# A change to a kernel

A Trainium2 kernel in Tile for eight cores. Each change is traced through the code before it is run; then its result is given, and at the end why.

## The inputs

From the reference program:

~~~python
D_MODEL = 1024
BATCH = 1
SEQ = 1024
DEPTH = 1
GLA_HEADS = 4
GLA_DK = D_MODEL // 2
GLA_DV = D_MODEL
GLA_HK = GLA_DK // GLA_HEADS
GLA_HV = GLA_DV // GLA_HEADS
GLA_RANK = 16
GLA_TAU = 16.0
GLA_CHUNK = 64
SB_HEADS = 8
SB_WIDTH = D_MODEL
SB_HD = SB_WIDTH // SB_HEADS
SB_BLOCK = 128
N_BRANCH = 2
EPS = 1e-6
SPLIT_SIZES = [GLA_DK, GLA_DK, GLA_DV, GLA_DV, GLA_RANK,
               SB_WIDTH, SB_WIDTH, SB_WIDTH, SB_WIDTH, N_BRANCH * D_MODEL]
SPLIT_IDX = [int(v) for v in np.cumsum(SPLIT_SIZES)[:-1]]
IN_COLS = int(sum(SPLIT_SIZES))
kernel_name = "gla_stickbreaking_gated_hybrid"
_drawn_inputs = setup_float32
def setup_float32(seed: int = 0) -> dict:
    key = jax.random.key(0)
    ks = jax.random.split(key, 12)
    f = jnp.float32
    x = jax.random.normal(ks[0], (BATCH, SEQ, D_MODEL), f)
    norm_g = 1.0 + 0.02 * jax.random.normal(ks[1], (D_MODEL,), f)
    w_in = jax.random.normal(ks[2], (D_MODEL, IN_COLS), f) * D_MODEL ** -0.5
    w_dec_up = jax.random.normal(ks[3], (GLA_RANK, GLA_DK), f) * GLA_RANK ** -0.5
    b_dec = 0.1 * jax.random.normal(ks[4], (GLA_DK,), f)
    gla_norm_g = 1.0 + 0.02 * jax.random.normal(ks[5], (GLA_HV,), f)
    w_pa = jax.random.normal(ks[6], (GLA_DV, D_MODEL), f) * GLA_DV ** -0.5
    w_pb = jax.random.normal(ks[7], (SB_WIDTH, D_MODEL), f) * SB_WIDTH ** -0.5
    b_gate = 0.01 * jax.random.normal(ks[8], (N_BRANCH * D_MODEL,), f)
    w_o = jax.random.normal(ks[9], (D_MODEL, D_MODEL), f) * D_MODEL ** -0.5
    final_g = 1.0 + 0.02 * jax.random.normal(ks[10], (D_MODEL,), f)
    return {"x": x, "norm_g": norm_g, "w_in": w_in, "w_dec_up": w_dec_up, "b_dec": b_dec,
            "gla_norm_g": gla_norm_g, "w_pa": w_pa, "w_pb": w_pb, "b_gate": b_gate,
            "w_o": w_o, "final_g": final_g}
def setup_float32(seed=0):
    import zlib
    import numpy as np
    out = dict(_drawn_inputs(seed))
    spreads = {}
    factors = {'norm_g': 3.724, 'b_dec': 4.247, 'gla_norm_g': 23.771, 'b_gate': 27.805, 'final_g': 8.518}
    for name, (base, spread) in spreads.items():
        noise = np.random.default_rng([zlib.crc32(name.encode()), seed]).standard_normal(out[name].shape)
        drawn = base * np.exp(spread * noise) if base else spread * noise
        out[name] = __import__('jax').numpy.asarray(drawn.astype(out[name].dtype))
    for name, factor in factors.items():
        out[name] = (out[name] * factor).astype(out[name].dtype)
    return out
def setup_inputs():
    return {k: jnp.asarray(v).astype(jnp.bfloat16) for k, v in setup_float32(0).items()}
~~~

## The kernel

This version passes the check below. Parts that the changes do not touch are left out, as marked.

~~~python
import contextlib
import math
import numpy as np
import concourse.bass as bass
import concourse.tile as tile
from concourse import mybir
from concourse.libnrt import PhysicalAddress, get_dma_mask_from_physical, logical_to_physical_core_id
AF = mybir.ActivationFunctionType
ALU = mybir.AluOpType
BF = mybir.dt.bfloat16
F32 = mybir.dt.float32
EPS = 1e-6
GROUPS = [list(range(8))]
def input_shard_spec():
    return {}
def rev(ap):
    dims = [list(d) for d in ap.ap]
    step, n = dims[-1]
    dims[-1] = [-step, n]
    return bass.AP(ap.tensor, ap.offset + step * (n - 1), dims)
def engines_for(src, dsts, n):
    used = {}
    load = [0] * 16
    order = sorted(dsts, key=lambda d: bin(get_dma_mask_from_physical(src, d)).count("1"))
    for d in order:
        legal = [e for e in range(16) if get_dma_mask_from_physical(src, d) >> e & 1]
        pick = sorted(legal, key=lambda e: (load[e], e))[:n]
        for e in pick:
            load[e] += 1
        used[d] = sum(1 << e for e in pick)
    return used
def kernel(tc, ins, outs):
    nc = tc.nc
# ... lines 34 to 42 stand in the diff
    def wcols(start, n):
        return w_in[:, bass.ds(start, n)].rearrange("(k p) c -> p k c", p=128)
    with (
        tc.sbuf_pool(name="const", bufs=1) as cp,
        tc.sbuf_pool(name="work", bufs=2) as wk,
# ... lines 48 to 54 stand in the diff
        wsg = cp.tile([128, 8, 128], BF, name="wsg", tag="wsg")
        wgx = cp.tile([128, 8, 128], BF, name="wgx", tag="wgx")
        wgg = cp.tile([128, 8, 128], BF, name="wgg", tag="wgg")
        wn = cp.tile([128, 8, 256], BF, name="wn")
        wrk = cp.tile([128, 8, 16], BF, name="wrk")
        wma = cp.tile([128, 8, 1024], BF, name="wma", tag="wma")
# ... lines 61 to 111 stand in the diff
        neghalf = cp.tile([128, 8], F32, name="neghalf")
        epsb = cp.tile([128, 1], F32, name="epsb")
# ... lines 114 to 156 stand in the diff
                accs.append(sqs[0])
                return
            an = wk.tile([128, 1024], BF, name="acc", tag="A", bufs=2)
            nc.vector.tensor_tensor(out=an[:], in0=accs[-1][:], in1=sqs[k][:], op=ALU.add)
            accs.append(an)
        qT = cp.tile([128, 1024], BF, name="qT")
        kT = cp.tile([128, 1024], BF, name="kT")
        for k in range(8):
            sq = wk.tile([128, 1024], BF, name="sq", tag=("sm", "PB")[k % 2])
            nc.scalar.activation(out=sq[:], in_=xall[:, k, :], func=AF.Square)
            sqs.append(sq)
# ... lines 168 to 193 stand in the diff
        nc.gpsimd.tensor_scalar(out=nbdec[:], in0=bdec[:], scalar1=-1.0, scalar2=None, op0=ALU.mult)
# ... lines 195 to 270 stand in the diff
        gngf = cp.tile([128, 1], F32, name="gngf")
# ... lines 272 to 277 stand in the diff
                base = arm.logical - rank
                items = items_of(rank)
                if not items:
                    continue
                phys = [logical_to_physical_core_id(base + d, arm.node_id_4, trn_type="TRN2") for d, _, _ in items]
                masks = engines_for(int(arm) % 128, phys, n)
                sm_ = sem(rank) if callable(sem) else sem
                trs = []
                for (d, o, i), ph in zip(items, phys):
                    pa = PhysicalAddress.from_phys(ph, node_id=arm.node_id_4)
                    trs.append(bass.RemoteDMATransfer(
                        dma_engine_mask=masks[ph], src=bass.Src(i),
                        dst=bass.Dst(o, rid=pa.rid, pnc=pa.pnc, write_sem=sm_.sem)))
                cc.remote_dma_fused(trs)
        send(s_gx, lambda r: [(r & 6, gx2[:, r & 1, :], gx[:]), (r | 1, gx2[:, r & 1, :], gx[:])], 8)
        cc.wait_inc(s_gx, 16, acquire=[gx2[:]], expected_ns=2500)
        def hold(t, after):
            nc.gpsimd.tensor_copy(t, after)
        hold(wma[0:1, 2, 0:1], gx[0:1, 1023:1024])
        for h in range(1, 4):
            big(wma, wm_a, h)
        for h in range(4):
            big(wmb, wm_b, h)
        for h in range(4):
            big(wpa, ins["w_pa"], h)
        sgg = cp.tile([128, 1024], BF, name="sgg")
        ssg = cp.tile([128, 1024], BF, name="ssg")
        def gate_gl(p, g):
            gl = wk.tile([128, 512], BF, name="gl", tag="gl")
            nc.vector.tensor_tensor(out=gl[:], in0=p[:], in1=rbc[:, g * 512:(g + 1) * 512], op=ALU.mult)
            return gl
        def gate_sig(gl):
            sgt = wk.tile([128, 512], BF, name="sgt", tag="sgt")
            nc.scalar.activation(out=sgt[:], in_=gl[:], func=AF.Sigmoid)
            return sgt
        def gate_mul(dst, g, gl, sgt):
            nc.gpsimd.tensor_tensor(out=dst[:, g * 512:(g + 1) * 512], in0=gl[:], in1=sgt[:], op=ALU.mult)
        fillers = []
        def fill(cols):
            while fillers and (cols > 0 or fillers[0][0] == 0):
                c, f = fillers.pop(0)
                f()
                cols -= c
        def fill_gate(w, dst, g):
            box = []
            def one(k):
                if k == 0:
                    box.append(mm_ps())
                nc.tensor.matmul(box[0][:], lhsT=w[:, k, :], rhs=u[:, k, g * 512:(g + 1) * 512],
                                 start=(k == 0), stop=(k == 7))
            def done():
                gl = gate_gl(box[0], g)
                gate_mul(dst, g, gl, gate_sig(gl))
            fillers.extend((512, lambda k=k: one(k)) for k in range(8))
            fillers.append((0, done))
        def fill_rows(w, rhs, q, done):
            box = []
            def one(c):
                if c == 0:
                    box.append(mm_ps())
                blk = (q * 4 + c) & 7
                for k in range(8):
                    nc.tensor.matmul(box[0][:, c * 128:(c + 1) * 128], lhsT=w[:, k, blk * 128:(blk + 1) * 128],
                                     rhs=rhs[:, k, :], start=(k == 0), stop=(k == 7))
            fillers.extend((1024, lambda c=c: one(c)) for c in range(4))
            fillers.append((0, lambda: done(box[0], q)))
        osb = cp.tile([128, 8, 128], BF, name="osb")
        sbst = {}
        PBs = [wk.tile([128, 1025], F32, name="PB", tag="PB") for _ in range(2)]
        for t in PBs:
            nc.gpsimd.memset(t[:, 1024:1025], 1.0)
        def sb_z(i):
            L = (i + 1) * 128
            il = slice(i * 128, (i + 1) * 128)
            sm = wk.tile([128, 1024], F32, name="sm", tag="sm")
            for c0 in range(0, L, 512):
                c1 = min(L, c0 + 512)
                z = tile_ps("z", 2)
                d0 = min(c1, L - 128)
                if d0 > c0:
                    nc.tensor.matmul(z[:, 0:d0 - c0], lhsT=qT[:, il], rhs=kT[:, c0:d0], start=True, stop=True)
                if c1 == L:
                    nc.tensor.matmul(z[:, L - 128 - c0:L - c0], lhsT=qT[:, il], rhs=kT[:, L - 128:L], start=True, stop=False)
                    nc.tensor.matmul(z[:, L - 128 - c0:L - c0], lhsT=ident[:], rhs=zmask[:], start=False, stop=True)
                nc.scalar.activation(out=sm[:, c0:c1], in_=z[:, 0:c1 - c0], func=AF.Sigmoid, scale=rq[:, 1, i:i + 1])
            sbst[i] = sm
        def sb_scan(i):
            L = (i + 1) * 128
            sm = sbst[i]
            nc.vector.tensor_tensor_scan(out=rev(PBs[i % 2][:, 1024 - L:1024]), data0=rev(sm[:, 0:L]), data1=rev(sm[:, 0:L]),
                                         initial=1.0, op0=ALU.mult, op1=ALU.bypass)
        def sb_a(i, m):
            L = (i + 1) * 128
            PB = PBs[i % 2]
            A = wk.tile([128, 1024], BF, name="A", tag="A")
            if m:
                nc.gpsimd.tensor_tensor(out=A[:, L - m:L], in0=PB[:, 1025 - m:1025], in1=PB[:, 1024 - m:1024], op=ALU.subtract)
            if L > m:
                nc.vector.tensor_tensor(out=A[:, 0:L - m], in0=PB[:, 1025 - L:1025 - m], in1=PB[:, 1024 - L:1024 - m], op=ALU.subtract)
            sbst[i] = A
        def sb_t(i):
            A = sbst[i]
            ta = ps.tile([128, 8, 128], BF, tag="gg" if i in (1, 3) else "tp", bufs=2 if i in (1, 3) else 1, name="tp")
            for j in range(i + 1):
                nc.tensor.transpose(ta[:, j, :], A[:, j * 128:(j + 1) * 128], ident[:])
            AT = wk.tile([128, 8, 128], BF, name="AT")
            nc.scalar.activation(out=AT[:, 0:i + 1, :], in_=ta[:, 0:i + 1, :], func=AF.Copy)
            sbst[i] = AT
        ob = {}
        def sb_av(i):
            AT = sbst[i]
            if i % 4 == 3:
                ob[i // 4] = tile_ps("o", 1) if i > 3 else gg_ps()
            po = ob[i // 4]
            c = (i % 4) * 128
            for j in range(i + 1):
                nc.tensor.matmul(po[:, c:c + 128], lhsT=nat[:, j, 0:128], rhs=AT[:, j, :], start=(j == 0), stop=(j == i))
        def sb_o(h):
            nc.vector.tensor_tensor(out=osb[:, h * 4:h * 4 + 4, :], in0=ob[h][:, 0:512].rearrange("p (a t) -> p a t", a=4),
                                    in1=ssg[:, h * 512:(h + 1) * 512].rearrange("p (a t) -> p a t", a=4), op=ALU.mult)
        kt = cp.tile([128, 8, 2, 64], BF, name="kt")
        q2 = cp.tile([128, 8, 2, 64], BF, name="q2")
        kd = cp.tile([128, 8, 2, 64], BF, name="kd")
        qe, ke = gx2[:, 0, :], gx2[:, 1, :]
        ke4 = ke.rearrange("p (a c b) -> p a c b", c=2, b=64)
        qe4 = qe.rearrange("p (a c b) -> p a c b", c=2, b=64)
        ktf = kt[:].rearrange("p a c b -> p (a c b)")
        kdf = kd[:].rearrange("p a c b -> p (a c b)")
        q2f = q2[:].rearrange("p a c b -> p (a c b)")
        ogla = cp.tile([128, 8, 129], BF, name="ogla")
        at = cp.tile([128, 1024], BF, name="at", tag="wsq")
        ktn = cp.tile([128, 7, 128], BF, name="ktn", tag="wsk")
        Sb = cp.tile([128, 7, 128], BF, name="Sb", tag="wgx")
# ... lines 411 to 418 stand in the diff
            nc.scalar.activation(out=kt[:, :, 1, :], in_=ke4[:, :, 1, :], func=AF.Copy)
        def gla_kd():
            for a in hs:
                nc.gpsimd.tensor_tensor(out=kd[:, a], in0=kt[:, a], in1=Po[:, a, :].unsqueeze(2).to_broadcast([128, 4, 2, 64]), op=ALU.mult)
        def gla_q2():
            for a in hs:
                nc.gpsimd.tensor_tensor(out=q2[:, a, 1, :], in0=qe4[:, a, 1, :], in1=Pe[:, a, :].to_broadcast([128, 4, 64]), op=ALU.mult)
            nc.scalar.activation(out=q2[:, :, 0, :], in_=qe4[:, :, 0, :], func=AF.Copy)
        def gla_attn():
            for h in range(2):
                pa = mm_ps()
                for c in range(4):
                    b = h * 4 + c
                    bl = slice(b * 128, (b + 1) * 128)
                    nc.tensor.matmul(pa[:, c * 128:c * 128 + 64], lhsT=ke[:, bl], rhs=qe[:, b * 128:b * 128 + 64], start=True, stop=True)
                    nc.tensor.matmul(pa[:, c * 128 + 64:c * 128 + 128], lhsT=ktf[:, bl], rhs=qe[:, b * 128 + 64:b * 128 + 128], start=True, stop=True)
                nc.vector.tensor_tensor(out=at[:, h * 512:(h + 1) * 512].rearrange("p (b t) -> p b t", b=4), in0=pa[:].rearrange("p (b t) -> p b t", b=4),
                                        in1=cmask[:].unsqueeze(1).to_broadcast([128, 4, 128]), op=ALU.mult)
        def gla_ktn():
            tk = ps.tile([128, 8, 128], BF, tag="tp", bufs=1, name="tp")
            for b in range(7):
                nc.tensor.transpose(tk[:, b, :], kdf[:, b * 128:(b + 1) * 128], ident[:])
            nc.scalar.activation(out=ktn[:], in_=tk[:, 0:7, :], func=AF.Copy)
        def gla_G():
            pG = [gg_ps(), gg_ps()]
            for b in range(7):
                nc.tensor.matmul(pG[b // 4][:, b % 4 * 128:b % 4 * 128 + 128], lhsT=ktn[:, b, :], rhs=nat[:, b, 128:256], start=True, stop=True)
            return pG
        def gla_S(pG):
            for b in range(7):
                Gb = pG[b // 4][:, b % 4 * 128:b % 4 * 128 + 128]
                if b == 0:
                    nc.vector.tensor_copy(Sf[:, 0, :], Gb)
                else:
                    nc.vector.scalar_tensor_tensor(out=Sf[:, b, :], in0=Sf[:, b - 1, :], scalar=PeP[:, b:b + 1],
                                                   in1=Gb, op0=ALU.mult, op1=ALU.add)
                if b == 3:
                    nc.gpsimd.tensor_copy(Sb[:, 0:4, :], Sf[:, 0:4, :])
            nc.gpsimd.tensor_copy(Sb[:, 4:7, :], Sf[:, 4:7, :])
        def gla_out():
            po = [gg_ps(), gg_ps()]
            for b in range(8):
                bl = slice(b * 128, (b + 1) * 128)
                pb = po[b // 4][:, b % 4 * 128:b % 4 * 128 + 128]
                nc.tensor.matmul(pb, lhsT=nat[:, b, 128:256], rhs=at[:, bl], start=True, stop=(b == 0))
                if b > 0:
                    nc.tensor.matmul(pb, lhsT=Sb[:, b - 1, :], rhs=q2f[:, bl], start=False, stop=True)
            for h in range(2):
                hl = slice(h * 512, (h + 1) * 512)
                nc.scalar.activation(out=osq[:, hl], in_=po[h][:], func=AF.Square)
                nc.vector.scalar_tensor_tensor(out=ogla[:, h * 4:h * 4 + 4, 0:128], in0=po[h][:].rearrange("p (b t) -> p b t", b=4),
                                               scalar=gngf[:], in1=sgg[:, hl].rearrange("p (b t) -> p b t", b=4),
                                               op0=ALU.mult, op1=ALU.mult)
        def gla_ss():
            pso = tile_ps("z", 2)
            for b in range(8):
                nc.tensor.matmul(pso[:, b:b + 1], lhsT=osq[:, b * 128:(b + 1) * 128], rhs=ones[:, 0:1], start=True, stop=True)
            nc.vector.tensor_copy(ogla[:, :, 128], pso[:, 0:8])
        gates = cp.tile([128, 16, 128], BF, name="gates", tag="bc")
        def mg_done(p, q):
            for c in range(4):
                blk = q * 4 + c
                nc.scalar.activation(out=gates[:, blk, :], in_=p[:, c * 128:(c + 1) * 128], func=AF.Sigmoid,
# ... lines 482 to 495 stand in the diff
        gl0 = gate_gl(p0, 0)
        sg0 = gate_sig(gl0)
        sb_a(7, 0)
        sb_z(6)
        gla_kd()
        gl1 = gate_gl(p1, 1)
        sg1 = gate_sig(gl1)
        gla_q2()
        gate_mul(sgg, 0, gl0, sg0)
        gate_mul(sgg, 1, gl1, sg1)
        nat2(4)
        sb_t(7)
        sb_scan(6)
        gla_attn()
        sb_z(5)
        nat2(6)
        sb_a(6, 256)
        sb_scan(5)
        gla_ktn()
        fill_gate(wsg, ssg, 1)
        fill_rows(wma, hown, 0, mg_done)
        fill_gate(wsg, ssg, 0)
        fill_rows(wma, hown, 1, mg_done)
        for q in (2, 3):
            fill_rows(wmb, hown, q, mg_done)
        fill(2048)
        sb_t(6)
        pG = gla_G()
        sb_z(4)
        sb_av(7)
        sb_a(5, 128)
        gla_S(pG)
        sb_scan(4)
        sb_a(4, 128)
        fill(1024)
        sb_t(5)
        sb_z(3)
        fill(512)
        sb_av(6)
        sb_scan(3)
        sb_a(3, 128)
        gla_out()
        sb_z(2)
        sb_t(4)
        fill(512)
        sb_av(5)
        sb_scan(2)
        sb_a(2, 0)
        fill(2048)
        sb_z(1)
        sb_t(3)
        gla_ss()
        send(s_gla, lambda r: [(d, rgla[:, r, :], ogla[:, d, :]) for d in range(8)], 2)
        cc.wait_inc(s_gla, 16, acquire=[rgla[:]], expected_ns=2500)
        hold(wpb[0:1, 0, 0:1], ogla[0:1, 7, 128:129])
        for h in range(4):
            big(wpb, ins["w_pb"], h)
        sb_av(4)
        sb_scan(1)
        sb_a(1, 0)
        sb_o(1)
        fill(2048)
        sb_t(2)
        sb_z(0)
        sb_scan(0)
        sb_a(0, 0)
        sb_av(3)
        fill(2048)
        sb_t(1)
        sb_av(2)
        fill(2048)
        sb_t(0)
        sb_av(1)
        fill(2048)
        sb_av(0)
        ss4 = cp.tile([128, 4], F32, name="ss4")
        nc.vector.tensor_reduce(out=ss4[:], in_=rgla[:, :, 128:129].rearrange("p (h c) o -> p h c o", c=2),
                                axis=mybir.AxisListType.XY, op=ALU.add)
        nc.vector.tensor_scalar(out=ss4[:], in0=ss4[:], scalar1=1.0 / 256, scalar2=EPS, op0=ALU.mult, op1=ALU.add)
        rn = cp.tile([128, 4], F32, name="rn")
        nc.gpsimd.tensor_tensor(out=rn[:], in0=ss4[:], in1=neghalf[:, 0:4], op=ALU.pow)
# ... lines 577 to 580 left out
        wo = cp.tile([128, 8, 1024], BF, name="wo", tag="wma")
        send(s_sb, lambda r: [(d, rsb[:, r, :], osb[:, d, :]) for d in range(8)], 2)
        cc.wait_inc(s_sb, 16, acquire=[rsb[:]], expected_ns=2500)
        fill(4096)
        hold(wo[0:1, 0, 0:1], osb[0:1, 0, 0:1])
        for h in range(4):
            big(wo, ins["w_o"], h)
        ld(xown[:], x2d[bass.ds(pid * 128, 128), :])
        ld(fg[:], ins["final_g"][:].partition_broadcast(128))
        prn = tile_ps("z", 2)
        for h4 in range(4):
            for part in range(2):
                nc.tensor.matmul(prn[:, h4 * 128:(h4 + 1) * 128], lhsT=rnh[:, part, h4:h4 + 1].to_broadcast([128, 128]), rhs=ident[:],
# ... lines 594 to 596 left out
        rg4 = rgla[:].rearrange("p (h c) f -> p h c f", c=2)
        for c in range(2):
            nc.vector.tensor_tensor(out=oa[:, :, c, :], in0=rg4[:, :, c, 0:128], in1=prn3, op=ALU.mult)
        fill(1 << 20)
        oa8 = oa[:].rearrange("p h c t -> p (h c) t")
        ya = cp.tile([128, 8, 128], BF, name="ya", tag="ya")
        def ya_done(p, q):
            nc.vector.tensor_tensor(out=ya[:, q * 4:q * 4 + 4, :], in0=p[:].rearrange("p (a t) -> p a t", a=4),
                                    in1=gates[:, q * 4:q * 4 + 4, :], op=ALU.mult)
        mT = cp.tile([128, 8, 128], BF, name="mT", tag="wgg")
        def yb_done(p, q):
            yb = wk.tile([128, 4, 128], BF, name="yb", tag="sgt")
            nc.vector.tensor_tensor(out=yb[:], in0=p[:].rearrange("p (a t) -> p a t", a=4),
                                    in1=gates[:, 8 + q * 4:12 + q * 4, :], op=ALU.mult)
            nc.vector.tensor_tensor(out=mT[:, q * 4:q * 4 + 4, :], in0=yb[:], in1=ya[:, q * 4:q * 4 + 4, :], op=ALU.add)
        for q in range(2):
            fill_rows(wpa, oa8, q, ya_done)
        for q in range(2):
            fill_rows(wpb, rsb, q, yb_done)
        fill(1 << 20)
        nc.scalar.preload_act_table_set("natural_log_exp_and_others")
        fs = cp.tile([128, 2], F32, name="fs")
        sqj = wk.tile([128, 512], BF, name="sqj", tag="sgt")
        p2 = [tile_ps("z", 2) for g in range(2)]
        fb = cp.tile([128, 1], F32, name="fb")
        for g in range(2):
            nc.tensor.matmul(p2[g][:], lhsT=ident[:], rhs=xown[:, g * 512:(g + 1) * 512], start=True, stop=False)
# ... lines 624 to 627 left out
        for g in range(2):
            nc.scalar.activation(out=sqj[:], in_=p2[g][:], func=AF.Square, accum_out=fs[:, g:g + 1])
            if g == 0:
                nc.vector.tensor_scalar(out=fb[:], in0=fs[:, 0:1], scalar1=1.0 / 1024, scalar2=EPS, op0=ALU.mult, op1=ALU.add)
        frs = cp.tile([128, 1], F32, name="frs")
        nc.scalar.activation(out=frs[:], in_=fs[:, 1:2], func=AF.Ln, scale=1.0 / 1024, bias=fb[:])
        nc.scalar.activation(out=frs[:], in_=frs[:], func=AF.Exp, scale=-0.5)
        yo = cp.tile([128, 1024], BF, name="yo", tag="wsg")
        o3 = out[0].rearrange("(r p) f -> p r f", p=128)
        NP = 4
        W = 1024 // NP
        for g in range(NP):
            sl = slice(g * W, (g + 1) * W)
            nc.vector.scalar_tensor_tensor(out=yo[:, sl], in0=p2[g // 2][:, g % 2 * 256:g % 2 * 256 + 256], scalar=frs[:], in1=fg[:, sl], op0=ALU.mult, op1=ALU.mult)
            send(s_y[g], lambda r: [(0, yall[:, r, sl], yo[:, sl])] if r else [], 8)
        with tc.If(pid == 0):
            nc.sync.dma_start(out=o3[:, 0, :], in_=yo[:])
            for g in range(NP):
                sl = slice(g * W, (g + 1) * W)
                cc.wait_inc(s_y[g], 56, acquire=[yall[:, 1:8, sl]])
                nc.sync.dma_start(out=o3[:, 1:8, sl], in_=yall[:, 1:8, sl])
~~~

## The check

Each version is built for the chip and then run in the instruction-level simulator with its race detector on. The run must end, and the outputs must be finite and agree with the reference within bounds. A version can fail by a data race, a semaphore race, a deadlock, NaN or inf, wrong values, a read of memory that it has not written, or a refusal by the build. The simulator fills memory that was never written with NaN and refuses most reads of bytes that still belong to an earlier tile. Tile gives a tile its slot at its first write; tiles of one tag take their slots in the order in which the code first writes them, while other ready work may be reordered; a deadlock over slots is found when the kernel is built.

## Change 1, to the kernel above

~~~diff
--- before.py
+++ after.py
@@ -34,9 +34,6 @@
     x, w_in = ins["x"], ins["w_in"]
     out = outs[0]
     x2d = x[0]
-    pid = nc.partition_id()
-    hid = nc.s_assert_within(pid >> 1, 0, 3, skip_runtime_bounds_check_because="partition id is below 8")
-    par = pid & 1
     OFF_GQ, OFF_GV, OFF_GG, OFF_RK = 0, 1024, 2048, 3072
     OFF_SQ, OFF_SK, OFF_SV, OFF_SG, OFF_M = 3088, 4112, 5136, 6160, 7184
     SC = 128.0 ** -0.5
@@ -48,7 +45,6 @@
         tc.psum_pool(name="ps", bufs=1) as ps,
         contextlib.ExitStack() as es,
     ):
-        nc.scalar.preload_act_table_set("natural_log_exp_and_others")
         xall = cp.tile([128, 8, 1024], BF, name="xall", tag="big")
         wsq = cp.tile([128, 8, 128], BF, name="wsq", tag="wsq")
         wsk = cp.tile([128, 8, 128], BF, name="wsk", tag="wsk")
@@ -61,51 +57,60 @@
         wmb = cp.tile([128, 8, 1024], BF, name="wmb")
         wpa = cp.tile([128, 8, 1024], BF, name="wpa")
         wpb = cp.tile([128, 8, 1024], BF, name="wpb")
-        gn = cp.tile([128, 8], BF, name="gn")
+        gn8 = cp.tile([8, 128], BF, name="gn8")
         gng = cp.tile([128, 1], BF, name="gng")
         bdec = cp.tile([128, 1], BF, name="bdec")
         bgate = cp.tile([128, 16], BF, name="bgate")
         fg = cp.tile([128, 1024], BF, name="fg")
         wdec = cp.tile([16, 128], BF, name="wdec")
         xown = cp.tile([128, 1024], BF, name="xown")
+        u = cp.tile([128, 8, 1024], BF, name="u")
+        nat = cp.tile([128, 8, 256], BF, name="nat")
+        gx = cp.tile([128, 1024], BF, name="gx", tag="gx")
+        gx2 = cp.tile([128, 2, 1024], BF, name="gx2")
+        rgla = cp.tile([128, 8, 129], BF, name="rgla")
+        rsb = cp.tile([128, 8, 128], BF, name="rsb")
+        es.enter_context(tc.manual_schedule(engines={
+            mybir.EngineType.SP, mybir.EngineType.PE, mybir.EngineType.Activation, mybir.EngineType.DVE, mybir.EngineType.Pool}))
+        nc.scalar.preload_act_table_set("natural_log_exp_and_others")
         def ld(out_, in_):
             nc.sync.dma_start(out=out_, in_=in_)
-        def xt_load(k):
+        for k in range(8):
             nc.sync.dma_start_transpose(out=xall[:, k, :], in_=x2d[:, k * 128:(k + 1) * 128])
-        def whalf(w, off, h):
-            nc.scalar.dma_start(out=w[:, h * 4:h * 4 + 4, :], in_=w_in[h * 512:h * 512 + 512, bass.ds(pid * 128 + off, 128)]
+        nc.gpsimd.dma_start(out=gn8[:], in_=ins["norm_g"][:].rearrange("(k p) -> k p", p=128))
+        ident = cp.tile([128, 128], BF, name="ident")
+        nc.gpsimd.memset(ident[:], 0.0)
+        nc.gpsimd.affine_select(out=ident[:], in_=ident[:], compare_op=ALU.not_equal, fill=1.0,
+                                base=0, pattern=[[-1, 128]], channel_multiplier=1)
+        pp = nc.gpsimd.partition_id()
+        def whalf(w, col, h):
+            nc.gpsimd.dma_start(out=w[:, h * 4:h * 4 + 4, :], in_=w_in[h * 512:h * 512 + 512, bass.ds(col, 128)]
                                 .rearrange("(k p) c -> p k c", p=128))
+        for h in range(2):
+            whalf(wsq, pp * 128 + OFF_SQ, h)
+            whalf(wsk, pp * 128 + OFF_SK, h)
+            whalf(wgx, (pp >> 1) * 128 + (pp & 1) * 512 + OFF_GQ, h)
+        pid = nc.partition_id()
+        hid = nc.s_assert_within(pid >> 1, 0, 3, skip_runtime_bounds_check_because="partition id is below 8")
+        par = pid & 1
         table = np.zeros((2, 128, 2), np.float32)
         table[0, :, 0], table[0, :, 1] = -1.0 / 16, math.log(SC)
         table[1, :, 0], table[1, :, 1] = 1.0 / 16, 0.0
         esl = cp.tile([128, 2], F32, name="esl")
-        nc.scalar.dma_start(out=gn[:], in_=ins["norm_g"][:].rearrange("(k p) -> p k", p=128))
-        xt_load(0)
-        whalf(wsq, OFF_SQ, 0)
-        whalf(wsk, OFF_SK, 0)
-        xt_load(1)
-        xt_load(2)
-        whalf(wsq, OFF_SQ, 1)
-        xt_load(3)
-        whalf(wsk, OFF_SK, 1)
-        for k in range(4, 8):
-            xt_load(k)
         ld(wrk[:], wcols(OFF_RK, 16))
         ld(wdec[:], ins["w_dec_up"][:, bass.ds(hid * 128, 128)])
         ld(bdec[:], ins["b_dec"][bass.ds(hid * 128, 128)].unsqueeze(1))
         ld(wn[:, :, 0:128], wcols(pid * 128 + OFF_SV, 128))
         ld(wn[:, :, 128:256], wcols(pid * 128 + OFF_GV, 128))
         ld(esl[:], nc.inline_tensor(table, name="esltab")[bass.ds(par, 1)].rearrange("a p c -> (a p) c"))
-        ld(wgx[:], wcols(hid * 128 + par * 512 + OFF_GQ, 128))
+        ld(wgg[:], wcols(pid * 128 + OFF_GG, 128))
         ld(wsg[:], wcols(pid * 128 + OFF_SG, 128))
-        ld(wgg[:], wcols(pid * 128 + OFF_GG, 128))
         ld(gng[:], ins["gla_norm_g"][bass.ds(par * 128, 128)].unsqueeze(1))
         ld(bgate[:], ins["b_gate"][:].rearrange("(b p) -> p b", p=128))
         def big(dst, src2d, h):
             ld(dst[:, h * 2:h * 2 + 2, :], src2d[h * 256:h * 256 + 256, :].rearrange("(k p) c -> p k c", p=128))
         wm_a, wm_b = w_in[:, OFF_M:OFF_M + 1024], w_in[:, OFF_M + 1024:OFF_M + 2048]
         big(wma, wm_a, 0)
-        ident = cp.tile([128, 128], BF, name="ident")
         cmask = cp.tile([128, 128], F32, name="cmask")
         zmask = cp.tile([128, 128], BF, name="zmask")
         ones = cp.tile([128, 128], BF, name="ones")
@@ -114,43 +119,38 @@
         scmask = cp.tile([128, 16, 64], BF, name="scmask")
         nc.gpsimd.memset(ones[:], 1.0)
         nc.gpsimd.memset(epsb[:], EPS)
-        nc.gpsimd.memset(ident[:], 0.0)
-        nc.gpsimd.affine_select(out=ident[:], in_=ident[:], compare_op=ALU.not_equal, fill=1.0,
-                                base=0, pattern=[[-1, 128]], channel_multiplier=1)
+        nc.gpsimd.memset(scmask[:], 1.0)
+        nc.gpsimd.memset(scmask[:, :, 0:1], 0.0)
         nc.gpsimd.memset(zmask[:], 0.0)
         nc.gpsimd.affine_select(out=zmask[:], in_=zmask[:], compare_op=ALU.is_gt, fill=-30000.0,
                                 base=0, pattern=[[-1, 128]], channel_multiplier=1)
-        nc.gpsimd.memset(scmask[:], 1.0)
-        nc.gpsimd.memset(scmask[:, :, 0:1], 0.0)
         nc.gpsimd.memset(cmask[:], 1.0)
         nc.gpsimd.affine_select(out=cmask[:], in_=cmask[:], compare_op=ALU.is_ge, fill=0.0,
                                 base=0, pattern=[[1, 128]], channel_multiplier=-1)
         nc.gpsimd.memset(neghalf[:], -0.5)
-        gnf = cp.tile([128, 8], F32, name="gnf")
-        def tile_ps(tag, bufs):
-            return ps.tile([128, 512], F32, tag=tag, bufs=bufs, name=tag)
+        def tile_ps(tag, bufs=None):
+            return ps.tile([128, 512], F32, tag=tag, bufs=bufs or {"mm": 2, "z": 2, "tp": 1, "o": 1, "gg": 2}[tag], name=tag)
         def mm_ps():
             return tile_ps("mm", 2)
-        u = cp.tile([128, 8, 1024], BF, name="u")
-        nat = cp.tile([128, 8, 256], BF, name="nat")
-        gx = cp.tile([128, 1024], BF, name="gx", tag="gx")
-        gx2 = cp.tile([128, 2, 1024], BF, name="gx2")
-        rgla = cp.tile([128, 8, 129], BF, name="rgla")
-        rsb = cp.tile([128, 8, 128], BF, name="rsb")
+        def gg_ps():
+            return tile_ps("gg", 2)
         yall = cp.tile([128, 8, 1024], BF, name="yall", tag="big")
         cc = es.enter_context(tc.collective(replica_groups=GROUPS, shared_outs=[gx2[:], rgla[:], rsb[:], yall[:]], sems=7))
         s_gx, s_gla, s_sb, *s_y = cc.sems
-        es.enter_context(tc.manual_schedule(engines={mybir.EngineType.SP}))
-        es.enter_context(tc.manual_schedule(engines={
-            mybir.EngineType.PE, mybir.EngineType.Activation, mybir.EngineType.DVE, mybir.EngineType.Pool}))
         warm = wk.tile([128, 512], BF, name="warm", tag="gl")
         nc.vector.memset(warm[:], 0.0)
         pw = tile_ps("tp", 1)
-        for _ in range(9):
+        for _ in range(4):
             nc.tensor.matmul(pw[:], lhsT=warm[:, 0:128], rhs=warm[:], start=True, stop=True)
-        nc.vector.tensor_copy(gnf[:], gn[:])
+        gnf = cp.tile([128, 8], F32, name="gnf")
+        pgn = ps.tile([128, 8], BF, tag="gg", bufs=2, name="pgn")
+        nc.tensor.transpose(pgn[:], gn8[:], ident[0:8, 0:8])
+        for _ in range(4):
+            nc.tensor.matmul(pw[:], lhsT=warm[:, 0:128], rhs=warm[:], start=True, stop=True)
+        nc.vector.tensor_copy(gnf[:], pgn[:])
         pq = [mm_ps() for g in range(2)]
-        pk = [tile_ps("z", 2) for g in range(2)]
+        pk = [tile_ps("z") for g in range(2)]
+        pgx = [tile_ps(t) for t in ("tp", "o")]
         sqs, accs = [], []
         def add_sq(k):
             if k == 0:
@@ -168,26 +168,25 @@
             nc.vector.tensor_scalar(out=u[:, k, :], in0=xall[:, k, :], scalar1=gnf[:, k:k + 1], scalar2=None, op0=ALU.mult)
             if k > 0:
                 add_sq(k - 1)
-            for w, p in ((wsq, pq), (wsk, pk)):
+            for w, p in ((wsq, pq), (wsk, pk), (wgx, pgx)):
                 for g in range(2):
                     nc.tensor.matmul(p[g][:], lhsT=w[:, k, :], rhs=u[:, k, g * 512:(g + 1) * 512],
                                      start=(k == 0), stop=(k == 7))
-        nc.vector.tensor_copy(qT[:, 0:512], pq[0][:])
         add_sq(7)
         acc = accs[-1]
-        nc.vector.tensor_copy(qT[:, 512:1024], pq[1][:])
-        prk = tile_ps("o", 1)
-        for i in range(8):
-            for k in range(8):
-                nc.tensor.matmul(prk[:, i * 16:(i + 1) * 16], lhsT=u[:, k, i * 128:(i + 1) * 128], rhs=wrk[:, k, :],
-                                 start=(k == 0), stop=(k == 7))
-        pss = tile_ps("gg", 2)
+        for g in range(2):
+            nc.vector.tensor_copy(qT[:, g * 512:(g + 1) * 512], pq[g][:])
+        pss = gg_ps()
         for i in range(8):
             nc.tensor.matmul(pss[:, i:i + 1], lhsT=acc[:, i * 128:(i + 1) * 128], rhs=ones[:, 0:1], start=True, stop=True)
         rcol = cp.tile([128, 8], F32, name="rcol")
         nc.scalar.activation(out=rcol[:], in_=pss[:, 0:8], func=AF.Ln, scale=1.0 / 1024, bias=epsb[:])
         nc.scalar.activation(out=rcol[:], in_=rcol[:], func=AF.Exp, scale=-0.5)
-        nc.scalar.preload_act_table_set("softplus")
+        prk = gg_ps()
+        for i in range(8):
+            for k in range(8):
+                nc.tensor.matmul(prk[:, i * 16:(i + 1) * 16], lhsT=u[:, k, i * 128:(i + 1) * 128], rhs=wrk[:, k, :],
+                                 start=(k == 0), stop=(k == 7))
         rq = cp.tile([128, 2, 8], F32, name="rq")
         nc.gpsimd.tensor_scalar(out=rq[:, 1, :], in0=rcol[:], scalar1=-SC, scalar2=None, op0=ALU.mult)
         nbdec = cp.tile([128, 1], F32, name="nbdec")
@@ -195,76 +194,83 @@
         rkn = cp.tile([128, 8, 16], BF, name="rkn")
         nc.vector.tensor_tensor(out=rkn[:], in0=prk[:, 0:128].rearrange("p (a b) -> p a b", a=8),
                                 in1=rcol[:].unsqueeze(2).to_broadcast([128, 8, 16]), op=ALU.mult)
-        def nat_mm(i):
-            pn = mm_ps()
-            for k in range(8):
-                nc.tensor.matmul(pn[:, 0:256], lhsT=u[:, k, i * 128:(i + 1) * 128], rhs=wn[:, k, :],
-                                 start=(k == 0), stop=(k == 7))
-            return pn
-        def nat_ev(i, pn):
-            nc.vector.tensor_scalar(out=nat[:, i, :], in0=pn[:, 0:256], scalar1=rcol[:, i:i + 1], scalar2=None, op0=ALU.mult)
-        pn0 = nat_mm(0)
+        def nat_mm(i, p):
+            for j in (i, i + 1):
+                for k in range(8):
+                    nc.tensor.matmul(p[:, (j - i) * 256:(j - i) * 256 + 256], lhsT=u[:, k, j * 128:(j + 1) * 128], rhs=wn[:, k, :],
+                                     start=(k == 0), stop=(k == 7))
+        def nat_ev(j, p, eng):
+            pj = p[:, (j & 1) * 256:(j & 1) * 256 + 256]
+            if eng is nc.vector:
+                nc.vector.tensor_scalar(out=nat[:, j, :], in0=pj, scalar1=rcol[:, j:j + 1], scalar2=None, op0=ALU.mult)
+            else:
+                nc.scalar.activation(out=nat[:, j, :], in_=pj, func=AF.Copy, scale=rcol[:, j:j + 1])
+        rbc = cp.tile([128, 1024], F32, name="rbc")
+        rbl = cp.tile([128, 1024], F32, name="rbl", tag="f4")
+        pbs = []
+        for g in range(2):
+            pb = gg_ps()
+            nc.tensor.matmul(pb[:], lhsT=ones[:], rhs=acc[:, g * 512:(g + 1) * 512], start=True, stop=True)
+            pbs.append(pb)
+        pn0 = mm_ps()
+        nat_mm(0, pn0)
+        for g in range(2):
+            sl = slice(g * 512, (g + 1) * 512)
+            nc.scalar.activation(out=rbl[:, sl], in_=pbs[g][:], func=AF.Ln, scale=1.0 / 1024, bias=epsb[:])
+        for g in range(2):
+            sl = slice(g * 512, (g + 1) * 512)
+            nc.scalar.activation(out=rbc[:, sl], in_=rbl[:, sl], func=AF.Exp, scale=-0.5)
+        nc.scalar.preload_act_table_set("softplus")
         rkT = cp.tile([16, 1024], BF, name="rkT")
-        tpr = ps.tile([128, 8, 128], BF, tag="tp", bufs=1, name="tp")
+        tpr = ps.tile([128, 8, 128], BF, tag="gg", bufs=2, name="tpr")
         for i in range(8):
             nc.tensor.transpose(tpr[0:16, i, :], rkn[:, i, :], ident[:])
         nc.vector.tensor_copy(rkT[:], tpr[0:16, :, :].rearrange("p a b -> p (a b)"))
-        nat_ev(0, pn0)
-        pn1 = nat_mm(1)
+        nat_ev(0, pn0, nc.vector)
+        nat_ev(1, pn0, nc.vector)
         sp = cp.tile([128, 1024], F32, name="sp", tag="sp")
-        for g in range(2):
-            pd = tile_ps(("tp", "o")[g], 1)
+        pds = []
+        for g in range(2):
+            pd = gg_ps()
             nc.tensor.matmul(pd[:], lhsT=wdec[:], rhs=rkT[:, g * 512:(g + 1) * 512], start=True, stop=True)
+            pds.append(pd)
             nc.scalar.activation(out=sp[:, g * 512:(g + 1) * 512], in_=pd[:], func=AF.Softplus,
                                  bias=nbdec[:], scale=-1.0)
         nc.scalar.preload_act_table_set("natural_log_exp_and_others")
-        nat_ev(1, pn1)
-        pbs = []
-        for g in range(2):
-            pb = tile_ps("gg", 2)
-            nc.tensor.matmul(pb[:], lhsT=ones[:], rhs=acc[:, g * 512:(g + 1) * 512], start=True, stop=True)
-            pbs.append(pb)
-        pn2 = nat_mm(2)
+        pn2 = mm_ps()
+        nat_mm(2, pn2)
+        for g in range(2):
+            sl = slice(g * 512, (g + 1) * 512)
+            nc.vector.tensor_tensor(out=kT[:, sl], in0=pk[g][:], in1=rbc[:, sl], op=ALU.mult)
         bc = cp.tile([128, 16, 64], F32, name="bc", tag="bc")
         bcf = bc[:].rearrange("p a b -> p (a b)")
-        nc.vector.tensor_tensor_scan(out=bcf, data0=scmask[:].rearrange("p a b -> p (a b)"), data1=sp[:],
-                                     initial=0.0, op0=ALU.mult, op1=ALU.add)
-        rbc = cp.tile([128, 1024], F32, name="rbc")
-        rbl = cp.tile([128, 1024], F32, name="rbl", tag="f4")
+        scf = scmask[:].rearrange("p a b -> p (a b)")
+        pgs = wk.tile([128, 1024], F32, name="pgs", tag="sm")
         for g in range(2):
             sl = slice(g * 512, (g + 1) * 512)
-            nc.scalar.activation(out=rbl[:, sl], in_=pbs[g][:], func=AF.Ln, scale=1.0 / 1024, bias=epsb[:])
+            nc.vector.tensor_tensor(out=pgs[:, sl], in0=pgx[g][:], in1=rbc[:, sl], op=ALU.mult)
         for g in range(2):
             sl = slice(g * 512, (g + 1) * 512)
-            nc.scalar.activation(out=rbc[:, sl], in_=rbl[:, sl], func=AF.Exp, scale=-0.5)
-        nat_ev(2, pn2)
-        pn3 = nat_mm(3)
-        nat_ev(3, pn3)
+            nc.vector.tensor_tensor_scan(out=bcf[:, sl], data0=scf[:, sl], data1=sp[:, sl],
+                                         initial=0.0, op0=ALU.mult, op1=ALU.add)
         def proj(w, g, tag="mm"):
-            p = tile_ps(tag, 2 if tag == "mm" else 1)
+            p = tile_ps(tag)
             for k in range(8):
                 nc.tensor.matmul(p[:], lhsT=w[:, k, :], rhs=u[:, k, g * 512:(g + 1) * 512],
                                  start=(k == 0), stop=(k == 7))
             return p
-        pgx = [proj(wgx, g, ("tp", "o")[g]) for g in range(2)]
-        for g in range(2):
-            sl = slice(g * 512, (g + 1) * 512)
-            nc.vector.tensor_tensor(out=kT[:, sl], in0=pk[g][:], in1=rbc[:, sl], op=ALU.mult)
+        p0 = proj(wgg, 0)
+        nat_ev(2, pn2, nc.vector)
+        nat_ev(3, pn2, nc.vector)
         E = cp.tile([128, 1024], F32, name="E", tag="f4")
-        rE = cp.tile([128, 1024], F32, name="rE", tag="sp")
         Pl = cp.tile([128, 8, 2], F32, name="Pl")
-        nc.scalar.activation(out=Pl[:], in_=bc[:, :, 63].rearrange("p (a c) -> p a c", c=2), func=AF.Exp, scale=-1.0 / 16)
         for g in range(2):
             sl = slice(g * 512, (g + 1) * 512)
             nc.scalar.activation(out=E[:, sl], in_=bcf[:, sl], func=AF.Exp, scale=esl[:, 0:1], bias=esl[:, 1:2])
-        for g in range(2):
-            sl = slice(g * 512, (g + 1) * 512)
-            nc.vector.tensor_tensor(out=rE[:, sl], in0=E[:, sl], in1=rbc[:, sl], op=ALU.mult)
-            nc.vector.tensor_tensor(out=gx[:, sl], in0=pgx[g][:], in1=rE[:, sl], op=ALU.mult)
+            nc.vector.tensor_tensor(out=gx[:, sl], in0=pgs[:, sl], in1=E[:, sl], op=ALU.mult)
+        nc.scalar.activation(out=Pl[:], in_=bc[:, :, 63].rearrange("p (a c) -> p a c", c=2), func=AF.Exp, scale=-1.0 / 16)
         nc.scalar.preload_act_table_set("sigmoid_and_others")
         Pe, Po = Pl[:, :, 0:1], Pl[:, :, 1:2]
-        PeP = cp.tile([128, 8], F32, name="PeP")
-        nc.gpsimd.tensor_tensor(out=PeP[:], in0=Pl[:, :, 0], in1=Pl[:, :, 1], op=ALU.mult)
         hown = cp.tile([128, 8, 128], BF, name="hown")
         own = bass.ds(pid * 128, 128)
         nc.gpsimd.tensor_tensor(out=hown[:], in0=u[:, :, own], in1=rbc[:, own].unsqueeze(1).to_broadcast([128, 8, 128]), op=ALU.mult)
@@ -272,6 +278,8 @@
         nc.gpsimd.tensor_copy(gngf[:], gng[:])
         bgf = cp.tile([128, 16], F32, name="bgf")
         nc.gpsimd.tensor_copy(bgf[:], bgate[:])
+        PeP = cp.tile([128, 8], F32, name="PeP")
+        nc.gpsimd.tensor_tensor(out=PeP[:], in0=Pl[:, :, 0], in1=Pl[:, :, 1], op=ALU.mult)
         def send(sem, items_of, n):
             for arm in tc.SwitchCoreId([mybir.EngineType.Pool], n=128):
                 rank = arm.logical % 8
@@ -411,8 +419,6 @@
         Sf = cp.tile([128, 7, 128], F32, name="Sf", tag="sp")
         osq = cp.tile([128, 1024], BF, name="osq", tag="gx")
         hs = [slice(0, 4), slice(4, 8)]
-        def gg_ps():
-            return tile_ps("gg", 2)
         def gla_kt():
             for a in hs:
                 nc.gpsimd.tensor_tensor(out=kt[:, a, 0, :], in0=ke4[:, a, 0, :], in1=Pe[:, a, :].to_broadcast([128, 4, 64]), op=ALU.mult)
@@ -482,14 +488,10 @@
                                      bias=bgf[:, blk:blk + 1])
         def nat2(i):
             p = gg_ps()
+            nat_mm(i, p)
             for j in (i, i + 1):
-                for k in range(8):
-                    nc.tensor.matmul(p[:, (j - i) * 256:(j - i) * 256 + 256], lhsT=u[:, k, j * 128:(j + 1) * 128], rhs=wn[:, k, :],
-                                     start=(k == 0), stop=(k == 7))
-            for j in (i, i + 1):
-                nc.scalar.activation(out=nat[:, j, :], in_=p[:, (j - i) * 256:(j - i) * 256 + 256], func=AF.Copy, scale=rcol[:, j:j + 1])
+                nat_ev(j, p, nc.scalar)
         sb_z(7)
-        p0 = proj(wgg, 0)
         p1 = proj(wgg, 1)
         sb_scan(7)
         gla_kt()
~~~

### Trace

1. Hunks, in order.
   - Top: the definitions of `pid`, `hid` and `par` move down; the first table preload moves.
   - Constants: `gn` [128,8] becomes `gn8` [8,128]; `u`, `nat`, `gx`, `gx2`, `rgla`, `rsb` are declared earlier.
   - One `manual_schedule` over five engines now precedes the loads.
   - Loads: `wsq`, `wsk` and `wgx` go by `nc.gpsimd.dma_start` with `pp`; `ident` is built early.
   - `tile_ps` gets default buffer counts; `gg_ps` moves up.
   - Warm-up is 4+4 matmuls; `gnf` comes through a PE transpose into `pgn` (tag gg).
   - `pgx` (tags tp, o) joins the main k loop; `prk`, `pss`, `pbs`, `tpr`, `pds` use gg.
   - `nat_mm` fills two blocks per bank; `pgs` (tag sm) replaces `rE`; the scan is split in halves.
   - `PeP` moves; `p0` moves up; `nat2` reuses `nat_mm` and `nat_ev`.

2. Names before use. The loads that use `pid`, `hid` and `par` (`wdec`, `bdec`, `wn`, `esl`, `wgg`, `wsg`, `gng` and, much later, `xown`) stand after their new definitions. `whalf` uses only `pp`, defined just above. `wcols` takes its offset as an argument. `gn`, `xt_load` and `rE` have no remaining printed use. `gg_ps` is defined before `pss`. No name is missing.

3. Offsets. Are the new weight columns right? For core 7, `wsq` starts at 7*128+3088 = 3984 and `wsk` at 5008, as before. For `wgx`, core 7 gives 3*128+512+0 = 896, equal to the old `hid * 128 + par * 512`; core 0 gives 0. Should the shift be bounded only by 7, the end is 7*128+512+128 = 1536, against `w_in`'s 9232 columns. The missing `s_assert_within` therefore does not threaten this slice. Each `whalf` covers rows h*512 to h*512+511 into k = 4h to 4h+3, so both halves fill all eight k.

4. The loads' engines. The weight copies are bf16 to bf16, plain, on the Pool queue; the Trainium skill's DMA page reserves the plain transpose for the SP and ACT queues, and all eight `dma_start_transpose` calls remain on SP, a single transposing stream. Each half has 128*4 = 512 runs of 256 bytes; six make 3072, well below what a 16-KiB-per-partition carveout over 16 partitions holds at 16 bytes each (16384). Tile tracks the DMA writes of `wsq`, `wsk`, `wgx` before the matmuls.

5. `gnf`. `gn8[k, p]` is norm_g[k*128+p]. The transpose takes an [8,128] input, identity `ident[0:8, 0:8]`, and gives `pgn[p, k]`, just what `gn[p, k]` held. Output dtype equals input dtype, bf16. Could the narrow transpose output misplace elements? The PSUM page says pairs fill aligned words for unit step and even runs; 8 elements from the bank start satisfy this. A VectorE bf16 read of PSUM is legal. `ident` is written by memset and `affine_select` on Pool before use, and Tile supplies the wait.

6. PSUM count: mm 2, z 2, tp 1, o 1, gg 2 = 8 banks. In the k loop pq holds mm, pk z, pgx tp and o. `pw` held tp; its last access is the second warm group, before k=0 on PE, so pgx[0] gets the bank. Each bank has one accumulation group through k = 0 (start), 3 (neither), 7 (stop), so no other `first_mm` clears its bits.

7. Slot cycle on gg? First writes: pgn s0, pss s1, prk s0, pb0 s1, pb1 s0, tpr s1, pd0 s0, pd1 s1.
   - prk waits for the DVE copy to `gnf`, long earlier.
   - pb0 waits for the ACT Ln reading pss.
   - pb1 waits for `rkn` on DVE, which needs prk (earlier on PE) and `rcol` (ACT, fed by pss).
   - tpr waits for the Ln of pb0.
   - pd0 waits for the Ln of pb1; pd1 for the `rkT` copy reading tpr.
   - nat2(4) waits for softplus 0 and nat2(6) for softplus 1.
   Every holder's reader stands earlier in its engine's order and needs no later PE work; the chain runs forward.

8. The mm tag: pq0, pq1, then pn0, pn2, p0, p1. pn0 and pn2 wait for the two `qT` copies on DVE, which precede `rkn`. p0 waits for `nat_ev(0)` and `nat_ev(1)`; those stand after `rkT` and before kT. p1 waits for nat_ev 2 and 3, fed by `nat_mm(2, pn2)`, earlier on PE. Forward again.

9. DVE and ACT cross order. DVE: rkn, rkT, nat_ev 0,1, kT, pgs, scans, nat_ev 2,3, gx. ACT: rcol, rbl, rbc, softplus, E0, E1, Pl, sigmoid of `sb_z(7)`. kT and pgs need rbc; rbc needs only pb0, pb1. Softplus needs rkT, ahead of kT. Scans need sp; E needs the scans; gx needs E. `sb_z(7)` takes the z banks after both kT instructions. No loop appears. tp and o are freed by the pgs products before `sb_t(7)` and `sb_av(7)`.

10. The sm tag, two slots: sq0, sq2, sq4, sq6, pgs, sm7, sm6. pgs waits for sq4's add (DVE, earlier); sm7 for sq6; sm6 for gx, which reads pgs on DVE before `sb_scan(7)`. A 4096-byte row fits, since `sm` itself is F32 by 1024.

11. Values. pgs*E = pgx*rbc*E, the old product in another grouping. Does splitting the scan lose a carry? Index 512 is block 8, column 0, where `scmask` is 0, so the old scan reset there as well; `initial=0.0` is equivalent. E halves each cover full blocks. `nat_mm(0)`, `(2)`, `(4)`, `(6)` cover blocks 0 to 7; each block is scaled by its own `rcol[:, j]`, and `pj` picks (j&1)*256, matching (j-i)*256 as i is even.

12. Bank sharing in `nat_mm`. Block j=i+1 starts with `start=True` and clears the first block's bits. The first block has finished all 8 k and its data stay, so nothing is lost. `nat_ev` is written after both groups, and bank-level tracking makes its engine wait (DVE for blocks 0 to 3, ACT for blocks 4 to 7).

13. Reused storage: rbl then E in f4, with rbc's Exp before E on the same ACT order and a tracked release; sp then Sf, with the scans reading sp long before `gla_S`; wgx then Sb, after the k loop. `yall` shares "big" with xall, and the collective is still entered after the loads are written and before their reads, as earlier. `PeP` is written on Pool before `gla_S` reads it.

14. The collective is now entered inside the manual schedule, so its Pool instructions take their written place. Behind them stand only instructions that follow from local loads, and the sends and `wait_inc` lines keep their counts. Space growth is `gn8`'s 256 bytes against 16, negligible.

15. Weighing. No fault was met. The riskiest new access is `pb1`, taking the bank of `prk` while PE waits for `rkn`; it closes because `rkn` needs only prk and `rcol`, both earlier. Remaining doubt lies in how the builder bounds `pp >> 1` and takes the nested contexts. The forecast is a pass.

Verdict before the run: it passes the check (chance of passing: 80 in 100).

### Result

The version passed the check.

## Why change 1 passed

A near version deadlocked:

~~~text
concourse.bass_interp.DeadlockException: Deadlock detected!
Tile xall_103 (needed by I-135, InstDmaTransposeAnt from kernel.py::82) is waiting for a slot of tag 'big' of pool 'const' (bufs=1); all of that tag's slots are held by yall_128.
If the tiles on a line above must be live at the same time, raise bufs= for their tag or give some of them another tag.
Core 0, ins I-136, InstDmaTransposeAnt from kernel.py::82 deadlocked waiting for instruction I-135, InstDmaTransposeAnt from kernel.py::82 to start in instruction I-136
Core 0, ins I-137, InstDmaTransposeAnt from kernel.py::82 deadlocked waiting for instruction I-136, InstDmaTransposeAnt from kernel.py::82 to start in instruction I-137
[cut]
~~~

From that version to this one:

~~~diff
--- before.py
+++ after.py
@@ -71,7 +71,4 @@
         rgla = cp.tile([128, 8, 129], BF, name="rgla")
         rsb = cp.tile([128, 8, 128], BF, name="rsb")
-        yall = cp.tile([128, 8, 1024], BF, name="yall", tag="big")
-        cc = es.enter_context(tc.collective(replica_groups=GROUPS, shared_outs=[gx2[:], rgla[:], rsb[:], yall[:]], sems=7))
-        s_gx, s_gla, s_sb, *s_y = cc.sems
         es.enter_context(tc.manual_schedule(engines={
             mybir.EngineType.SP, mybir.EngineType.PE, mybir.EngineType.Activation, mybir.EngineType.DVE, mybir.EngineType.Pool}))
@@ -138,4 +135,7 @@
         def gg_ps():
             return tile_ps("gg", 2)
+        yall = cp.tile([128, 8, 1024], BF, name="yall", tag="big")
+        cc = es.enter_context(tc.collective(replica_groups=GROUPS, shared_outs=[gx2[:], rgla[:], rsb[:], yall[:]], sems=7))
+        s_gx, s_gla, s_sb, *s_y = cc.sems
         warm = wk.tile([128, 512], BF, name="warm", tag="gl")
         nc.vector.memset(warm[:], 0.0)
~~~

The place most easily broken is the single slot of tag `big`: `xall` and `yall` share it in `const`, which has `bufs=1`. By the stated checker rule, a tile takes its slot at its first write, and tiles of one tag do so in code order.

The near version entered `tc.collective(... shared_outs=[..., yall[:]] ...)` above the transposing loads. Its message says `xall_103`, needed by I-135, waits for tag `big`, "held by yall_128". The `tile()` call takes no slot, and the lines that the repair moves are the only ones above the loads that name `yall`, so the collective's entry claimed the slot. `yall` is last read in the closing `nc.sync.dma_start(out=o3[:, 1:8, sl], ...)`, and `yo` descends from `xall`, so the slot could not come free: a cycle found while building, with no program for a chip.

Here `nc.sync.dma_start_transpose(out=xall[:, k, :], ...)` stands above `yall` and `tc.collective`, so `xall` takes the slot first. It is released after the `u` products and the `Square` activations, on DVE and ACT. Their Pool inputs (`gn8`, `ident`) are written above the collective, so that release waits on no Pool instruction behind the collective's entry. The kernel before the change had the same order: `xt_load` before the collective.

The trace in hindsight. Step 13 decided it: "the collective is still entered after the loads are written". The line is right, but the step did not say that the reverse order locks the `big` slot, and step 15 ranked `pb1` as riskiest instead.

False: step 14, "Behind them stand only instructions that follow from local loads". Later on Pool, `gla_kt` reads `ke4`, a view of `gx2`, which the `send` on `s_gx` fills from other cores.

Recounted and holding: offsets 3984, 5008, 896 and 1536; 3072 runs; eight PSUM banks; the gg, mm and sm slot orders; the scan reset at index 512.

The pass settles step 15's doubts about bounding `pp >> 1` and the nested contexts. It does not show whether the simulator models step 4's descriptor capacity.

To carry over. When loads or a collective's entry move in a Tile kernel, check for each buffer in `shared_outs` that shares a one-slot tag whether the other tile's first write still comes earlier in the code, and that its readers need nothing that waits for the entry.
